# A change to a kernel

A Trainium2 kernel in raw Bass for eight cores. Each change is traced through the code before it is run; then its result is given, and at the end why.

## The inputs

From the reference program:

~~~python
D_MODEL = 1024
BATCH = 1
SEQ = 1024
DEPTH = 1
CHUNK = 64
WINDOW = 128
WIN_CHUNKS = WINDOW // CHUNK
HEAD_DIM = 64
N_Q_HEADS = 8
N_KV_HEADS = 2
Q_PER_KV = N_Q_HEADS // N_KV_HEADS
ATTN_WIDTH = N_Q_HEADS * HEAD_DIM
KV_WIDTH = N_KV_HEADS * HEAD_DIM
ROPE_THETA = 10000.0
CONV_WIDTH = D_MODEL // 2
CONV_K = 3
D_FF = 2816
FFN_RES = 0.5
ALPHA = (2.0 * DEPTH) ** 0.25
BETA = (8.0 * DEPTH) ** -0.25
LN_EPS = 1e-5
N_COND = 9
MAX_OFFSET = 1 << 14
SPLIT_Q = ATTN_WIDTH
SPLIT_K = SPLIT_Q + KV_WIDTH
SPLIT_V = SPLIT_K + KV_WIDTH
SPLIT_CB = SPLIT_V + CONV_WIDTH
SPLIT_CC = SPLIT_CB + CONV_WIDTH
SPLIT_CX = SPLIT_CC + CONV_WIDTH
SPLIT_GA = SPLIT_CX + D_MODEL
IN_WIDTH = SPLIT_GA + D_MODEL
kernel_name = "hybrid_swa_shortconv_macaron_encoder"
~~~

The reference program's inputs, by name, type and shape, before any split over the cores:

~~~text
x: float32 [1, 1024, 1024]
c: float32 [1, 1024]
positions: int32 [1, 1024]
w_cond: float32 [1, 1024, 9216]
b_cond: float32 [1, 9216]
ffn1_w1: float32 [1, 1024, 2816]
ffn1_w3: float32 [1, 1024, 2816]
ffn1_w2: float32 [1, 2816, 1024]
ln1_g: float32 [1, 1024]
ln1_b: float32 [1, 1024]
w_in: float32 [1, 1024, 4352]
attn_sinks: float32 [1, 8]
conv_w: float32 [1, 3, 512]
w_branch_attn: float32 [1, 512, 1024]
w_branch_conv: float32 [1, 512, 1024]
w_out: float32 [1, 1024, 1024]
ln2_g: float32 [1, 1024]
ln2_b: float32 [1, 1024]
ffn2_w1: float32 [1, 1024, 2816]
ffn2_w3: float32 [1, 1024, 2816]
ffn2_w2: float32 [1, 2816, 1024]
ln3_g: float32 [1, 1024]
ln3_b: float32 [1, 1024]
~~~

## The kernel

This version passes the check below. Parts that the changes do not touch are left out, as marked.

~~~python
from contextlib import ExitStack
import concourse.bass as bass
from concourse import mybir
import numpy as np
F32 = mybir.dt.float32
F32R = mybir.dt.float32r
I32 = mybir.dt.int32
ALU = mybir.AluOpType
ACT = mybir.ActivationFunctionType
AX = mybir.AxisListType
P = 128
CORES = 8
D = 1024
# ... lines 14 to 16 left out
HALO = CHUNK
KEYS = HALO + TOK
BAND = 2 * CHUNK
KD = D // P
# ... lines 21 to 24 left out
GROUP = Q_HEADS // KV_HEADS
# ... lines 26 to 37 left out
UNIT = 2048
NB = 512
RAW_SLOTS = 9
# ... lines 41 to 68 left out
MIX_PARTS = [("q", 2), ("gate_b", 2), ("kv", 1), ("gate_c", 2), ("conv_x", 2), ("ma0", 2),
             ("ma1", 2), ("mc0", 2), ("mc1", 2), ("a0", 1), ("c0", 1), ("a1", 1), ("c1", 1),
             ("out", 4)]
MIX = {}
for name_, n_ in MIX_PARTS:
    MIX[name_] = list(range(at_, at_ + n_))
# ... lines 75 to 81 left out
TAIL_PIECES = [(0, 0, 256), (0, 256, 512), (1, 0, 512), (0, 512, 768), (0, 768, 1024),
# ... lines 83 to 85 left out
SPLIT_NO = {w: i for i, w in enumerate(SPLIT)}
# ... lines 87 to 93 left out
START = [("cond", 0), ("cond", 1), ("weight", 0), ("weight", 1), ("cond", 2), ("cond", 3),
         ("weight", 2), ("weight", 3), ("cond", 4), ("cond", 5), ("weight", 4), ("weight", 5),
         ("cond", 6), ("weight", 6), ("weight", 7), ("cond", 7)]
def stream_order():
    order, c = list(START), KD
    after = {}
# ... lines 100 to 102 left out
    for part, n in (("gate_c", 0), ("gate_c", 1), ("conv_x", 0), ("conv_x", 1), ("ma0", 0),
                    ("ma0", 1), ("ma1", 0), ("mc0", 0), ("mc1", 0), ("a1", 0)):
        after[MIX[part][n]] = 1
    after[UP2[1][1]], after[UP2[3][1]], after[DOWN2[4][0]] = 1, 1, 2
    for w in range(N_START, N_WEIGHTS):
        order.append(("weight", w))
        for _ in range(after.get(w, 0)):
            order.append(("cond", c))
            c += 1
    assert c == N_COND_UNITS
    return order
# ... lines 114 to 120 stand in the diff
T_SINK = T_CONV + CONV_K * CONV_TILES
T_INV = T_SINK + Q_HEADS
T_EPS = T_INV + ROPE_HALF
T_HASHALO = T_EPS + 1
T_MASK = T_HASHALO + 1
T_EYE = T_MASK + 1
T_ALL = T_EYE + P
# ... lines 128 to 130 left out
CW3 = float(np.float32(TWO_PI - CW1 - CW2))
ROUND = float(1.5 * 2.0 ** 23)
PI_BELOW = float(np.nextafter(np.float32(np.pi), np.float32(0)))
Y = 4
YH = 6
Y_PARTS = [[(0, 512, Y), (512, 1024, Y + 1)], [(0, 512, Y), (512, 768, Y + 1), (768, 1024, 7)]]
GATE_BANK = [[0, 4] + [0] * (N_CHUNKS - 2), [2] * N_CHUNKS]
# ... lines 138 to 144 stand in the diff
               + [(k, 0, part) for k in range(4, 7) for part in range(2)]
               + [(k, 1, part) for part in range(2) for k in range(4, 7)]
               + [(7, j, part) for j in range(2) for part in range(2)],
# ... lines 148 to 153 stand in the diff
            return ctx.enter_context(nc.semaphore(name))
        at = [nc.sbuf_base + (-nc.sbuf_base) % 32]
        def place(name, shape, dt=F32, offset=None):
            size = 4 * int(np.prod(shape[1:]))
            size += (-size) % 32
            if offset is None:
                offset = at[0]
# ... lines 161 to 163 left out
        raw, _ = place("raw", [P, RAW_SLOTS, UNIT])
        w_hi, _ = place("w_hi", [P, SPLIT_SLOTS, UNIT], F32R)
        w_lo, _ = place("w_lo", [P, RAW_SLOTS, UNIT], F32R, nc.sbuf_base + (-nc.sbuf_base) % 32)
        h_a, _ = place("h_a", [P, KD, 2 * P], F32R)
        h_b, _ = place("h_b", [P, KD, P], F32R)
        h_full, _ = place("h_full", [P, KD, KEYS])
        silu_c, _ = place("silu_c", [P, D])
        xm, _ = place("xm", [P, D])
        pre, _ = place("pre", [P, D])
        ln_rows, _ = place("ln_rows", [P, N_ROWS, D])
        grow, _ = place("grow", [P, D])
        tab, _ = place("tab", [P, T_ALL])
        pos_i, _ = place("pos_i", [P, 2], I32)
        pos_f, _ = place("pos_f", [P, 2])
        mod, _ = place("mod", [P, N_COND, KD])
        base, _ = place("base", [P, 2, KD])
        coef0, _ = place("coef0", [P, 2, KD])
        coef, _ = place("coef", [P, 2, 2, KD])
        gcol, _ = place("gcol", [P, KD])
        gate_col, _ = place("gate_col", [P, 3, KD])
        stats, _ = place("stats", [P, 2, 6 * len(Y_PARTS[1])])
        mv, _ = place("mv", [P, 2, 2])
        std, _ = place("std", [P, 2, 1])
        rstd, _ = place("rstd", [P, 2, 1])
        ang, _ = place("ang", [P, 2, ROPE_HALF])
        turn, _ = place("turn", [P, 2, ROPE_HALF])
        turns, _ = place("turns", [P, 2, ROPE_HALF])
        cos_t, _ = place("cos_t", [P, 2, ROPE_HALF])
        sin_t, _ = place("sin_t", [P, 2, ROPE_HALF])
        nsin_t, _ = place("nsin_t", [P, 2, ROPE_HALF])
        soft, _ = place("soft", [P, 6, Q_HEADS])
        warm, _ = place("warm", [P, 1])
        ones, _ = place("ones", [P, P])
# ... lines 197 to 206 left out
        hi_start, _ = place("hi_start", [P, SPLIT_SLOTS, UNIT], F32R, ffn_end)
# ... lines 208 to 245 left out
        sig_c, _ = place("sig_c", [P, D], F32, t2_at)
        mg_a, _ = place("mg_a", [P, KD, P], F32R, gc_at)
        mg_b, _ = place("mg_b", [P, KD, P], F32R, gch_at)
        mg, _ = place("mg", [P, D], F32, late)
        g_t, o = place("g_t", [P, 2 * len(TAIL), P], F32, ffn_end)
        assert end <= nc.sbuf_usable_end, (end, nc.sbuf_usable_end)
        ps = ctx.enter_context(nc.psum_tensor("ps", [P, 8, NB], F32))
# ... lines 253 to 257 left out
        eye = tab[:, T_EYE:T_EYE + P]
        eye_h = tab[0:HALO, T_EYE:T_EYE + HALO]
        has_halo = tab[:, T_HASHALO:T_HASHALO + 1]
        c_one = grow[0:1, :]
        xh_first = pre[0:HALO, :]
        raw_in = [sem(f"raw_in{i}") for i in range(RAW_SLOTS)]
        tab_in, c_in = sem("tab_in"), sem("c_in")
        xm_in, xh_in, pos_in = sem("xm_in"), sem("xh_in"), sem("pos_in")
        ones_made, c_spread, x_turned, xt_read, xh_kept = (
            sem("ones_made"), sem("c_spread"), sem("x_turned"), sem("xt_read"), sem("xh_kept"))
        tail_in = [sem(f"tail_in{i}") for i in range(len(TAIL_PIECES))]
        stored = sem("stored")
        hi_done, lo_done, cond_done, unit_mm = (sem("hi_done"), sem("lo_done"), sem("cond_done"),
                                                sem("unit_mm"))
        silu_c_done = sem("silu_c_done")
        rows_mm, rows_read = sem("rows_mm"), sem("rows_read")
        coef_done, h_made, h_hi, h_ready = sem("coef_done"), sem("h_made"), sem("h_hi"), sem("h_ready")
        silu_done, gate_moved, gate_sum, silu_h_done, up_moved = (
            sem("silu_done"), sem("gate_moved"), sem("gate_sum"), sem("silu_h_done"), sem("up_moved"))
        g_done, gh_done, g_turned, g_hi, g_ready = (sem("g_done"), sem("gh_done"), sem("g_turned"),
                                                    sem("g_hi"), sem("g_ready"))
        gate_made, grow_mm, grow_ready = sem("gate_made"), sem("grow_mm"), sem("grow_ready")
        y_half, y_moved, var_done, std_done, xn_done, xn_turned = (
            sem("y_half"), sem("y_moved"), sem("var_done"), sem("std_done"), sem("xn_done"),
            sem("xn_turned"))
        varh_done, stdh_done, xnh_done, xnh_turned = (sem("varh_done"), sem("stdh_done"),
                                                      sem("xnh_done"), sem("xnh_turned"))
        hh_made, hh_ready = sem("hh_made"), sem("hh_ready")
        angles_done, trig_done = sem("angles_done"), sem("trig_done")
        q_roped, k_roped, kh_roped, v_read, kv_moved, v_halo = (
            sem("q_roped"), sem("k_roped"), sem("kh_roped"), sem("v_read"), sem("kv_moved"),
            sem("v_halo"))
        qk_turned, qk_read, scores_mm, max_done, exp_done, sums_done, prob_done = (
            sem("qk_turned"), sem("qk_read"), sem("scores_mm"), sem("max_done"),
            sem("exp_done"), sem("sums_done"), sem("prob_done"))
        prob_turned, probt_read, av_mm, at_hi, at_ready = (
            sem("prob_turned"), sem("probt_read"), sem("av_mm"), sem("at_hi"), sem("at_ready"))
        gc_read, gc_moved, cx_moved, u_done, uh_done, gb_read = (
            sem("gc_read"), sem("gc_moved"), sem("cx_moved"), sem("u_done"), sem("uh_done"),
            sem("gb_read"))
        u_turned, ut_read, tap_done, conv_done, cv_hi, cv_ready = (
            sem("u_turned"), sem("ut_read"), sem("tap_done"), sem("conv_done"), sem("cv_hi"),
# ... lines 300 to 306 stand in the diff
        def _(sp):
            def slot_free(s):
                if s >= RAW_SLOTS:
                    kind, n = STREAM[s - RAW_SLOTS]
                    if kind == "weight":
                        sp.wait_ge(unit_mm, n + 1)
                    else:
# ... lines 314 to 318 left out
            sp.dma_start(tab[:, :], table).then_inc(tab_in, 16)
            for s in range(len(STREAM) - len(TAIL)):
                load_unit(s)
                if s == 0:
                    sp.dma_start(xm[:, :], x_main).then_inc(xm_in, 16)
                    sp.dma_start(xh_first, x_halo).then_inc(xh_in, 16)
                if s == len(START):
                    sp.dma_start(pos_i[:, :], pos).then_inc(pos_in, 16)
            def tail_columns(t, lo, hi):
                return t.rearrange("p (t d) -> p t d", d=D)[:, :, lo:hi]
            for w in TAIL:
                slot_free(PLACE[("weight", w)])
            for piece, (i, lo, hi) in enumerate(TAIL_PIECES):
                s = PLACE[("weight", TAIL[i])]
                sp.dma_start(tail_columns(raw[:, s % RAW_SLOTS, :], lo, hi),
                             tail_columns(stream[s], lo, hi)).then_inc(tail_in[piece], 16)
            for n in range(2):
                cols = slice(n * NB, (n + 1) * NB)
                sp.wait_ge(y_ready, n + 1)
                sp.dma_start(out[:, cols], xm[:, cols]).then_inc(stored, 16)
            sp.wait_ge(stored, 32)
        @block.tensor
        def _(pe):
            def products(dst, a, b, hi, lo, first, last):
                pe.matmul(dst, a, hi, start=first, stop=False)
                pe.matmul(dst, b, hi, start=False, stop=False)
                return pe.matmul(dst, a, lo, start=False, stop=last)
            def halo_products(dst, a, hi, lo, first, last):
                pe.matmul(dst, a, hi, start=first, stop=False)
                return pe.matmul(dst, a, lo, start=False, stop=last)
            def split_parts(w, cols):
                return (hi_tile(w)[:, cols],
                        w_lo[:, PLACE[("weight", w)] % RAW_SLOTS, cols])
            def plain_tile(w, kk, bank, k):
                s = PLACE[("weight", w)]
                slot = s % RAW_SLOTS
                if kk == 0:
                    pe.wait_ge(raw_in[slot], 16 * (s // RAW_SLOTS + 1))
                mm = pe.matmul(ps[:, bank, :], h_full[:, k, 0:P],
                               raw[:, slot, kk * NB:(kk + 1) * NB], start=(k == 0),
                               stop=(k == KD - 1))
                if kk == UNIT // NB - 1:
                    mm.then_inc(unit_mm, 1)
            def unit_tile(units, i, kk, bank, width, a, b, halo):
# ... lines 363 to 367 left out
                hi, lo = split_parts(w, slice(kk * width, (kk + 1) * width))
                mm = products(ps[:, bank, 0:width], a[:, k, 0:P], b[:, k, :], hi, lo, first, last)
                if halo is not None:
                    mm = halo_products(ps[:, halo, 0:width], a[:, k, P:2 * P], hi, lo, first, last)
                if kk == depth - 1:
                    mm.then_inc(unit_mm, 1)
# ... lines 374 to 393 left out
            def turn_g(f, j):
# ... lines 395 to 397 left out
                for t in range(FF_CHUNKS[j] // P):
                    cols = slice(t * P, (t + 1) * P)
                    mm = pe.transpose(ps[:, TURN_BANK[f][j], cols], g[:, cols], eye)
                if f == 0:
                    for t in range(FF_CHUNKS[j] // P):
                        mm = pe.transpose(ps[:, TURN_BANK[f][j] + 1, t * HALO:(t + 1) * HALO],
                                          g_h[:, t * P:(t + 1) * P], eye_h)
                mm.then_inc(g_turned, 1)
            def down_unit(f, j, i, own=True, halo=True):
# ... lines 407 to 410 left out
                for n, (c0, c1, bank) in enumerate(Y_PARTS[f]):
                    for t in range(2):
                        tile = 2 * i + t
                        hi, lo = split_parts(w, slice(t * D + c0, t * D + c1))
                        first, last = j == 0 and tile == 0, final and t == 1
                        if own:
                            mm = products(ps[:, bank, 0:c1 - c0], g_a[:, j % 2, tile, 0:P],
                                          g_b[:, j % 2, tile, :], hi, lo, first, last)
                        if halo and f == 0:
                            mm = halo_products(ps[:, YH + n, :], g_a[:, j % 2, tile, P:2 * P],
                                               hi, lo, first, last)
                    if final and own:
                        mm.then_inc(y_half, 1)
                if f == 1 or halo:
                    mm.then_inc(unit_mm, 1)
            def tail_piece(piece):
                i, lo, hi = TAIL_PIECES[piece]
                s = PLACE[("weight", TAIL[i])]
                c0, bank = next((c0, bank) for c0, c1, bank in Y_PARTS[1] if c0 <= lo < c1)
                pe.wait_ge(g_ready, 2 * N_CHUNKS - 1 + i)
                pe.wait_ge(tail_in[piece], 16)
                for t in range(2):
                    mm = pe.matmul(ps[:, bank, lo - c0:hi - c0], g_t[:, 2 * i + t, :],
                                   raw[:, s % RAW_SLOTS, t * D + lo:t * D + hi],
                                   start=False, stop=(i == 1 and t == 1))
                return mm
# ... lines 437 to 445 left out
            def row(bank, col):
                for k in range(KD):
                    mm = pe.transpose(ps[:, bank + k // 4, (k % 4) * P:(k % 4 + 1) * P],
                                      col[:, k:k + 1].broadcast_to([P, P]), eye)
                return mm
            def gate_row(i):
                pe.wait_ge(gate_made, i + 1)
                row(GROW_BANK[i], gate_col[:, i, :]).then_inc(grow_mm, 1)
            def gate_half_row(n):
                pe.wait_ge(gate_made, 3 + n)
                for k in range(4):
                    mm = pe.transpose(ps[:, GROW_BANK[2] + n, k * P:(k + 1) * P],
# ... lines 458 to 463 stand in the diff
                def halo(bank):
                    return bank + 1 if f == 0 else None
                for k, j, part in FIRST_TILES[f]:
                    i, kk = divmod(k, UNIT // NB)
                    units, bank = ((gate[j], GATE_BANK[f][j]), (up[j], UP_BANK[f][j]))[part]
                    ready(k)
                    if units[i] in PLAIN:
                        plain_tile(units[i], kk, bank, k)
                    else:
                        unit_tile(units, i, kk, bank, NB, h_a, h_b, halo(bank))
                for j in range(first, N_CHUNKS):
# ... lines 475 to 480 left out
                    bank = GATE_BANK[f][j]
                    project(gate[j], bank, FF_CHUNKS[j], halo=halo(bank),
# ... lines 483 to 488 left out
                    bank = UP_BANK[f][j]
                    project(up[j], bank, FF_CHUNKS[j], halo=halo(bank))
# ... lines 491 to 502 left out
                            down_unit(f, i, 1)
                        turn_g(f, j)
                last = N_CHUNKS - 1
                down_unit(f, last - 1, 0, halo=False)
                turn_g(f, last)
                if f == 1:
                    last_downs()
# ... lines 510 to 518 stand in the diff
                    mm = pe.transpose(ps[:, k // 4, (k % 4) * P:(k % 4 + 1) * P],
# ... lines 520 to 527 stand in the diff
                mm = pe.matmul(ps[:, C_BANK + n, :], ones[0:1, :], c_one[:, n * NB:(n + 1) * NB],
# ... lines 529 to 536 stand in the diff
                                  xm[:, k * P:(k + 1) * P], eye)
            mm.then_inc(x_turned, 1)
            pe.wait_ge(silu_c_done, 1)
            pe.wait_ge(xh_in, 16)
            for k in range(KD):
# ... lines 542 to 556 stand in the diff
            for k in range(KD):
                mm = pe.transpose(ps[:, 2, k * HALO:(k + 1) * HALO], pre_h[:, k * P:(k + 1) * P],
                                  eye_h)
            mm.then_inc(xnh_turned, 1)
            project_plain(MIX["gate_b"], 0)
            pe.wait_ge(h_ready, KD + KD // 2)
            pe.wait_ge(hh_ready, 1)
            project(MIX["kv"], 4, 2 * P, halo=6)
# ... lines 565 to 568 left out
            for j in range(GROUP):
                pe.transpose(ps[:, 1, j * P:(j + 1) * P], q_r[:, j * P:(j + 1) * P], eye)
            pe.transpose(ps[:, 2, 0:P], k_r[:, :], eye)
            pe.transpose(ps[:, 2, P:P + HALO], k_rh[:, :], eye_h).then_inc(qk_turned, 1)
            pe.wait_ge(gb_read, 1)
            for kk in range(UNIT // NB):
                unit_tile(MIX["conv_x"], 0, kk, 3, NB, h_a, h_b, 0)
# ... lines 576 to 578 left out
            for j in range(GROUP):
                for grp in range(KV_HEADS):
                    dims = slice(grp * HEAD_DIM, (grp + 1) * HEAD_DIM)
                    for n in range(TOK // CHUNK):
                        tokens, band = (slice(n * CHUNK, n * CHUNK + CHUNK),
                                        slice(n * CHUNK, n * CHUNK + BAND))
                        mm = pe.matmul(ps[tokens, SCORE_BANK[grp], j * BAND:(j + 1) * BAND],
                                       q_t[dims, j, tokens], k_t[dims, band], start=True, stop=True)
            mm.then_inc(scores_mm, 1)
            for kk in range(UNIT // NB):
                unit_tile(MIX["conv_x"], 1, kk, 3, NB, h_a, h_b, 0)
# ... lines 590 to 592 left out
            for i in range(CONV_TILES):
                pe.transpose(ps[:, 3, i * P:(i + 1) * P], u[:, i * P:(i + 1) * P], eye)
            for i in range(CONV_TILES):
                pe.transpose(ps[:, 0, i * HALO:(i + 1) * HALO], u_h[:, i * P:(i + 1) * P], eye_h)
            for i in range(CONV_TILES):
                mm = pe.transpose(ps[:, 2, i * P:(i + 1) * P], gate_b[:, i * P:(i + 1) * P], eye)
            mm.then_inc(u_turned, 1)
# ... lines 600 to 602 left out
            for h in range(Q_HEADS):
                mm = pe.transpose(ps[:, 5 + h // GROUP, (h % GROUP) * P:(h % GROUP + 1) * P],
                                  prob[:, h, :], eye)
            mm.then_inc(prob_turned, 1)
# ... lines 607 to 609 left out
            for n, values in enumerate((v_band, v_m)):
                tokens = slice(n * CHUNK, (n + 1) * CHUNK)
                for grp in range(KV_HEADS):
                    dims = slice(grp * HEAD_DIM, (grp + 1) * HEAD_DIM)
                    heads = slice(grp * GROUP, (grp + 1) * GROUP)
                    mm = pe.matmul(ps[dims, 3, :].rearrange("p (h t) -> p h t", h=GROUP)
                                   [:, :, tokens], values[:, dims], prob_t[:, heads, tokens],
                                   start=True, stop=True)
            mm.then_inc(av_mm, 1)
# ... lines 619 to 624 left out
            project(MIX["c0"], 1, NB, cv_a, cv_b)
            project(MIX["a1"], 2, NB, at_a, at_b)
            def turn_merged(n, bank):
                pe.wait_ge(mg_done, n + 1)
                for i in range(4):
                    k = 4 * n + i
                    mm = pe.transpose(ps[:, bank, i * P:(i + 1) * P], mg[:, k * P:(k + 1) * P], eye)
                mm.then_inc(mg_turned, 1)
            def out_unit(i):
                kh, n = divmod(i, 2)
# ... lines 635 to 644 stand in the diff
            project(MIX["c1"], 3, NB, cv_a, cv_b)
# ... lines 646 to 655 stand in the diff
        @block.scalar
        def _(act):
            split = 0
            def highs(upto):
                nonlocal split
                while split < len(SPLIT) and SPLIT[split] < upto:
                    s = PLACE[("weight", SPLIT[split])]
                    act.wait_ge(raw_in[s % RAW_SLOTS], 16 * (s // RAW_SLOTS + 1))
                    if split >= N_START:
                        before = split - (SPLIT_SLOTS if split >= N_START + SPLIT_SLOTS else N_START)
                        act.wait_ge(unit_mm, SPLIT[before] + 1)
# ... lines 667 to 671 left out
            def read_g(f, j):
# ... lines 673 to 681 left out
                hi = copy(g_a[:, j % 2, 0:n, 0:P],
                          ps[:, b, 0:n * P].rearrange("p (t c) -> p t c", c=P))
                if f == 0:
                    hi = copy(g_a[:, j % 2, 0:n, P:P + HALO],
                              ps[:, b + 1, 0:n * HALO].rearrange("p (t c) -> p t c", c=HALO))
                hi.then_inc(g_hi, 1)
            def silu_gate(f, j):
                done, n, b = f * N_CHUNKS + j, FF_CHUNKS[j], GATE_BANK[f][j]
                act.wait_ge(unit_mm, FFN[f][0][j][-1] + 1)
# ... lines 691 to 697 left out
            def silu_halo(j):
# ... lines 699 to 703 left out
                act.wait_ge(unit_mm, UP1[j][-1] + 1)
# ... lines 705 to 749 left out
            def root(i, rows, var, done, std_sem):
                act.wait_ge(var, done)
                act.activation(std[rows, i, :], mv[rows, i, 1:2], ACT.Sqrt, bias=tab[rows, T_EPS:T_EPS + 1])\
                    .then_inc(std_sem, 1)
            def load_root_table():
                act.activation(warm[:, :], tab[:, T_EPS:T_EPS + 1], ACT.Sqrt)
# ... lines 756 to 763 left out
            act.activation(silu_c[:, :].rearrange("p (b n) -> p b n", b=2),
                           ps[:, C_BANK:C_BANK + 2, :], ACT.Silu).then_inc(silu_c_done, 1)
            def read_row(r):
                act.wait_ge(rows_mm, r + 1)
                b = ROW_BANK[r]
                copy(ln_rows[:, r, :].rearrange("p (b n) -> p b n", b=2), ps[:, b:b + 2, :])\
                    .then_inc(rows_read, 1)
            def first_input(k):
                act.wait_ge(coef_done, k + 1)
                act.activation(h_full[:, k, :], h_full[:, k, :], ACT.Identity,
                               bias=coef0[:, 0, k:k + 1], scale=coef0[:, 1, k:k + 1])\
# ... lines 775 to 782 stand in the diff
                     ps[:, X_BANK + n, :].rearrange("p (k t) -> p k t", k=4)).then_inc(xt_read, 1)
            act.wait_ge(x_turned, 2)
# ... lines 785 to 798 stand in the diff
                .then_inc(y_moved, 1)
            modulate(0)
            root(1, slice(0, HALO), varh_done, 1, stdh_done)
            act.wait_ge(xnh_turned, 1)
            for k in range(KD):
                act.activation(h_full[:, k, P:KEYS], ps[:, 2, k * HALO:(k + 1) * HALO], ACT.Identity,
                               bias=coef[:, 0, 1, k:k + 1], scale=coef[:, 0, 0, k:k + 1])\
                    .then_inc(hh_made, 1)
            highs(MIX["gate_c"][0] + 1)
            act.wait_ge(unit_mm, MIX["gate_b"][-1] + 1)
            copy(gate_b[:, :], ps[:, 0, :]).then_inc(gb_read, 1)
            highs(MIX["kv"][-1] + 1 + AHEAD)
            act.wait_ge(unit_mm, MIX["kv"][-1] + 1)
# ... lines 812 to 816 left out
            act.wait_ge(unit_mm, MIX["gate_c"][-1] + 1)
# ... lines 818 to 824 left out
            act.wait_ge(unit_mm, MIX["conv_x"][-1] + 1)
# ... lines 826 to 837 left out
            for i in range(CONV_TILES):
                tap = act.activation(c_t[:, i, :], u_t[:, i, 0:TOK], ACT.Copy,
                                     scale=tab[:, T_CONV + i:T_CONV + i + 1])
# ... lines 841 to 846 left out
            def sigmoid(dst, n, part, bank):
                act.wait_ge(unit_mm, MIX[part][-1] + 1)
                act.activation(dst[:, n * NB:(n + 1) * NB], ps[:, bank, :], ACT.Sigmoid)\
# ... lines 850 to 858 left out
            highs(MIX["c0"][-1] + 1)
# ... lines 860 to 864 left out
            highs(MIX["c1"][-1] + 1)
            sigmoid(sig_c, 1, "mc1", 4)
            load_root_table()
            read_gate_row(1)
            def read_merged(n, bank):
                act.wait_ge(mg_turned, n + 1)
                copy(mg_a[:, 4 * n:4 * n + 4, :], ps[:, bank, :].rearrange("p (i t) -> p i t", i=4))\
                    .then_inc(mg_hi, 1)
# ... lines 873 to 881 stand in the diff
            root(0, slice(0, P), var_done, 3, std_done)
        @block.gpsimd
        def _(pool):
            pool.memset(ones[0:1, :], 1.0).then_inc(ones_made, 1)
            pool.wait_ge(xh_in, 16)
            pool.wait_ge(unit_mm, N_START)
            pool.tensor_copy(xh[:, :], xh_first).then_inc(xh_kept, 1)
        @block.vector
        def _(dve):
            at_unit = len(START)
            step = 0
            def mark(ins):
                nonlocal step
                ins.then_inc(dve_step, 1)
                step += 1
                return step
            def after(n):
                dve.wait_ge(dve_step, n)
            def cond_unit(c):
# ... lines 901 to 903 left out
                for n, (v, k) in enumerate(cond_blocks(c)):
                    row = raw[:, slot, n * D:(n + 1) * D]
                    dve.scalar_tensor_tensor(out=row, in0=row, scalar=1.0, in1=silu_c[:, :],
                                             op0=ALU.mult, op1=ALU.mult,
                                             accum_out=mod[:, v, k:k + 1]).then_inc(cond_done, 1)
            def first_coef(k):
                dve.wait_ge(cond_done, 2 * k + 2)
                dve.tensor_tensor(coef0[:, :, k:k + 1], mod[:, 0:2, k:k + 1], base[:, :, k:k + 1],
                                  ALU.add).then_inc(coef_done, 1)
# ... lines 913 to 918 left out
            def lows(upto):
                nonlocal at_unit
                end = max([PLACE[("weight", w)] for w in range(min(upto, N_WEIGHTS))]) + 1
                while at_unit < end:
                    kind, n = STREAM[at_unit]
                    at_unit += 1
                    if kind == "cond":
# ... lines 926 to 935 left out
            def sum_gate(j):
                n = FF_CHUNKS[j]
                dve.wait_ge(gate_moved, j + 1)
                dve.tensor_tensor(gate_h[:, 0:n], ps[0:HALO, GATE_BANK[0][j] + 1, 0:n], gate_h[:, 0:n],
                                  ALU.add).then_inc(gate_sum, 1)
            def gated(f, j):
                n, done = FF_CHUNKS[j], f * N_CHUNKS + j
                dve.wait_ge(silu_done, done + 1)
                dve.wait_ge(unit_mm, FFN[f][1][j][-1] + 1)
# ... lines 945 to 956 left out
            def split_g(f, j):
# ... lines 958 to 961 left out
                lo = dve.tensor_tensor(g_b[:, s, 0:n, :],
                                       ps[:, b, 0:n * P].rearrange("p (t c) -> p t c", c=P),
                                       g_a[:, s, 0:n, 0:P].bitcast(F32), ALU.subtract)
                if f == 0:
                    lo = dve.tensor_tensor(
# ... lines 967 to 969 left out
                lo.then_inc(g_ready, 1)
            def gate_column(i, factor, first=0, end=KD):
                v = (2, 5, 8)[i]
                dve.wait_ge(cond_done, v * KD + end)
                n = mark(dve.tensor_tensor(gate_col[:, i, first:end], mod[:, v, first:end],
                                           tab[:, T_BCOND + v * KD + first:T_BCOND + v * KD + end],
                                           ALU.add))
                after(n)
                dve.tensor_scalar(gate_col[:, i, first:end], gate_col[:, i, first:end], factor, None,
                                  ALU.mult).then_inc(gate_made, 1)
            def norm_coefs(i, blocks):
                sc, sh = (4, 3) if i == 0 else (7, 6)
                gain = tab[:, T_LN + 2 * i * KD:T_LN + (2 * i + 1) * KD]
                bias = tab[:, T_LN + (2 * i + 1) * KD:T_LN + (2 * i + 2) * KD]
                dve.wait_ge(cond_done, blocks)
                col = lambda v: tab[:, T_BCOND + v * KD:T_BCOND + (v + 1) * KD]
                n = mark(dve.tensor_tensor(gcol[:, :], mod[:, sc, :], col(sc), ALU.add))
                m = mark(dve.tensor_tensor(mod[:, sh, :], mod[:, sh, :], col(sh), ALU.add))
                after(n)
                n = mark(dve.tensor_scalar(gcol[:, :], gcol[:, :], 1.0, None, ALU.add))
                after(n)
                dve.tensor_tensor(coef[:, i, 0, :], gcol[:, :], gain, ALU.mult)
                n = mark(dve.tensor_tensor(coef[:, i, 1, :], gcol[:, :], bias, ALU.mult))
                after(n)
                dve.tensor_tensor(coef[:, i, 1, :], coef[:, i, 1, :], mod[:, sh, :], ALU.add)\
                    .then_inc(coef_done, 1)
            def ffn(f):
# ... lines 997 to 1006 left out
                    split_g(f, j)
                lows(gate[first][-1] + 1 + AHEAD)
                for j in range(first, N_CHUNKS):
                    lows(gate[j][-1] + 1 + AHEAD)
                    if f == 0:
                        sum_gate(j)
                        if j == 3:
# ... lines 1014 to 1021 stand in the diff
                        dve.wait_ge(trig_done, 1)
                        mark(dve.tensor_scalar(nsin_t[:, :, :], sin_t[:, :, :], -1.0, None, ALU.mult))
                    if j == N_CHUNKS - 1:
                        lows(down[j][-1] + 1)
                        if f == 0:
                            split_g(f, j)
                    else:
# ... lines 1029 to 1033 left out
            def angles():
                dve.wait_ge(pos_in, 16)
                n = mark(dve.tensor_copy(pos_f[:, :], pos_i[:, :]))
                after(n)
                for t in range(2):
                    n = mark(dve.tensor_scalar(ang[:, t, :], tab[:, T_INV:T_INV + ROPE_HALF],
                                               pos_f[:, t:t + 1], None, ALU.mult))
                after(n)
                for quarter, dst in ((0.25, turn), (0.0, ang)):
                    n = mark(dve.tensor_scalar(turns[:, :, :], ang[:, :, :], 1.0 / TWO_PI, quarter,
                                               ALU.mult, ALU.add))
                    after(n)
                    n = mark(dve.tensor_scalar(turns[:, :, :], turns[:, :, :], ROUND, -ROUND, ALU.add,
                                               ALU.add))
                    src = ang
                    for part in (CW1, CW2, CW3):
                        after(n)
                        n = mark(dve.scalar_tensor_tensor(out=dst[:, :, :], in0=turns[:, :, :],
                                                          scalar=-part, in1=src[:, :, :],
                                                          op0=ALU.mult, op1=ALU.add))
                        src = dst
                    after(n)
                    if quarter:
                        n = mark(dve.tensor_scalar(dst[:, :, :], dst[:, :, :], quarter * TWO_PI, None,
                                                   ALU.add))
# ... lines 1059 to 1061 left out
                    if quarter:
                        after(mark(last))
                    else:
                        last.then_inc(angles_done, 1)
            def norm_sums(parts):
                for n, (lo, hi, bank, gate, ready, count) in enumerate(parts):
                    cols = slice(lo, hi)
                    dve.wait_ge(grow_ready, gate)
                    dve.wait_ge(ready, count)
                    m = mark(dve.tensor_tensor(pre[:, cols], ps[:, bank, 0:hi - lo],
                                               grow[:, cols], ALU.mult))
                    after(m)
                    m = mark(dve.scalar_tensor_tensor(out=pre[:, cols], in0=xm[:, cols], scalar=ALPHA,
                                                      in1=pre[:, cols], op0=ALU.mult, op1=ALU.add))
                    after(m)
                    m = mark(dve.bn_stats(stats[:, 0, 6 * n:6 * n + 6], pre[:, cols]))
                after(m)
                dve.bn_aggr(mv[:, 0, :], stats[:, 0, 0:6 * len(parts)]).then_inc(var_done, 1)
            def norm_apply(i):
                dve.wait_ge(std_done, i + 1)
                m = mark(dve.reciprocal(rstd[:, 0, :], std[:, 0, :]))
                after(m)
                dve.tensor_scalar(pre[:, :], pre[:, :], mv[:, 0, 0:1], rstd[:, 0, :], ALU.subtract,
                                  ALU.mult).then_inc(xn_done, 1)
            def split_norm(i):
                for n in range(KD // 2):
                    ks = slice(2 * n, 2 * n + 2)
                    dve.wait_ge(h_made, KD * (i + 1) + 2 * n + 2)
                    m = mark(dve.tensor_copy(h_a[:, ks, 0:P], h_full[:, ks, 0:P]))
# ... lines 1091 to 1101 stand in the diff
                a = t1[rows, 0:heads * HEAD_DIM].rearrange("p (h d) -> p h d", d=ROPE_HALF)
                b = t2[rows, 0:heads * HEAD_DIM].rearrange("p (h s d) -> p h s d", h=heads, s=2)
                def over(table, times):
                    return table[rows, t, :].unsqueeze(1).broadcast_to([n, times, ROPE_HALF])
                dve.tensor_tensor(a, src.rearrange("p (h d) -> p h d", d=ROPE_HALF),
                                  over(cos_t, 2 * heads), ALU.mult)
                dve.tensor_tensor(b[:, :, 0, :], halves[:, :, 1, :], over(nsin_t, heads), ALU.mult)
                m = mark(dve.tensor_tensor(b[:, :, 1, :], halves[:, :, 0, :], over(sin_t, heads),
                                           ALU.mult))
                after(m)
                dve.tensor_tensor(dst, t1[rows, 0:heads * HEAD_DIM], t2[rows, 0:heads * HEAD_DIM],
                                  ALU.add).then_inc(done, 1)
            dve.wait_ge(tab_in, 16)
            dve.tensor_copy(base[:, 0, :], tab[:, T_BCOND:T_BCOND + KD])
            dve.tensor_scalar(base[:, 1, :], tab[:, T_BCOND + KD:T_BCOND + 2 * KD], 1.0, None, ALU.add)
            n = mark(dve.tensor_scalar(soft[:, 2, :], tab[:, T_SINK:T_SINK + Q_HEADS], -1.0, None,
                                       ALU.mult))
            after(n)
            dve.wait_ge(silu_c_done, 1)
            halves = [slice(n * NB, (n + 1) * NB) for n in range(2)]
            made = []
            for kind, n in START:
                if kind == "cond":
# ... lines 1125 to 1128 left out
                made = [n] if kind == "cond" else []
                if kind == "weight":
# ... lines 1131 to 1137 left out
            norm_sums([(*Y_PARTS[0][n], 1, y_half, 1 + n) for n in range(2)])
            own = slice(0, HALO)
# ... lines 1140 to 1142 left out
            n = mark(dve.tensor_tensor(banks, ps[own, YH:YH + 2, :], banks, ALU.add))
            after(n)
            n = mark(dve.tensor_tensor(y_s[:, :], y_s[:, :], grow[own, :], ALU.mult))
            after(n)
            n = mark(dve.scalar_tensor_tensor(out=pre_h[:, :], in0=xh[:, :], scalar=ALPHA,
                                              in1=y_s[:, :], op0=ALU.mult, op1=ALU.add))
            after(n)
            for i in range(2):
                n = mark(dve.bn_stats(stats[own, 1, 6 * i:6 * i + 6], pre_h[:, i * NB:(i + 1) * NB]))
# ... lines 1152 to 1156 left out
            dve.tensor_scalar(pre_h[:, :], pre_h[:, :], mv[own, 1, 0:1], rstd[own, 1, :],
                              ALU.subtract, ALU.mult).then_inc(xnh_done, 1)
            split_norm(0)
            dve.wait_ge(unit_mm, MIX["q"][-1] + 1)
# ... lines 1161 to 1168 left out
            dve.wait_ge(unit_mm, MIX["kv"][-1] + 1)
# ... lines 1170 to 1173 left out
            dve.tensor_tensor(k_h[:, :], ps[own, 6, 0:P], kv_s[:, 0:P], ALU.add).then_inc(v_halo, 1)
# ... lines 1175 to 1179 left out
            dve.tensor_tensor(gc_h[:, :], ps[own, 7, :], gc_s[:, :], ALU.add).then_inc(gc_read, 1)
# ... lines 1181 to 1194 left out
            dve.wait_ge(unit_mm, MIX["conv_x"][-1] + 1)
            dve.wait_ge(gc_read, 2)
            dve.tensor_tensor(u[:, :], ps[:, 3, :], gate_c[:, :], ALU.mult).then_inc(u_done, 1)
# ... lines 1198 to 1200 left out
            dve.tensor_tensor(u_h[:, :], u_h[:, :], gc_h[:, :], ALU.mult).then_inc(uh_done, 1)
            lows(MIX["ma1"][0] + 1)
            dve.wait_ge(exp_done, 1)
            n = mark(dve.tensor_tensor(soft[:, 0, :], soft[:, 4, :], soft[:, 5, :], ALU.add))
# ... lines 1205 to 1207 left out
            dve.tensor_scalar(u_t[:, :, 0:CONV_K - 1],
                              ps[:, 0, 0:CONV_TILES * HALO].rearrange("p (i t) -> p i t", t=HALO)
                              [:, :, HALO - CONV_K + 1:HALO], has_halo, None, ALU.mult)\
                .then_inc(ut_read, 1)
            dve.wait_ge(tap_done, 1)
            for tap in range(1, CONV_K):
                for i in range(CONV_TILES):
                    col = T_CONV + tap * CONV_TILES + i
                    n = mark(dve.scalar_tensor_tensor(out=c_t[:, i, :], in0=u_t[:, i, tap:tap + TOK],
                                                      scalar=tab[:, col:col + 1], in1=c_t[:, i, :],
                                                      op0=ALU.mult, op1=ALU.add))
                after(n)
            dve.tensor_tensor(c_t[:, :, :], c_t[:, :, :],
                              ps[:, 2, :].rearrange("p (i t) -> p i t", i=CONV_TILES), ALU.mult)\
# ... lines 1222 to 1227 left out
            residual(0)
            lows(MIX["c0"][-1] + 1)
# ... lines 1230 to 1232 left out
            def merge(n, a, a_bank, c, c_bank):
                cols = slice(n * NB, (n + 1) * NB)
                dve.wait_ge(sig_done, 3 + n)
                dve.wait_ge(unit_mm, MIX[a][-1] + 1)
                dve.tensor_tensor(mg[:, cols], sig_a[:, cols], ps[:, a_bank, :], ALU.mult)
                dve.wait_ge(unit_mm, MIX[c][-1] + 1)
                m = mark(dve.tensor_tensor(mg_t[:, :], sig_c[:, cols], ps[:, c_bank, :], ALU.mult))
                after(m)
                dve.tensor_tensor(mg[:, cols], mg[:, cols], mg_t[:, :], ALU.add).then_inc(mg_done, 1)
            def split_merged(n, bank):
                dve.wait_ge(mg_hi, n + 1)
                dve.tensor_tensor(mg_b[:, 4 * n:4 * n + 4, :],
                                  ps[:, bank, :].rearrange("p (i t) -> p i t", i=4),
                                  mg_a[:, 4 * n:4 * n + 4, :].bitcast(F32), ALU.subtract).then_inc(mg_ready, 1)
            lows(MIX["c1"][-1] + 1)
            merge(0, "a0", 7, "c0", 1)
            lows(MIX["out"][0] + 1)
            split_merged(0, 0)
            merge(1, "a1", 2, "c1", 3)
            lows(MIX["out"][1] + 1)
# ... lines 1253 to 1259 stand in the diff
            norm_sums([(lo, hi, bank, 3 + lo // NB, y_half, 3 + n)
                       for n, (lo, hi, bank) in enumerate(Y_PARTS[1])])
            dve.wait_ge(var_done, 3)
            for cols in halves:
                dve.scalar_tensor_tensor(out=pre[:, cols], in0=pre[:, cols], scalar=mv[:, 0, 0:1],
                                         in1=ln_rows[:, 4, cols], op0=ALU.subtract, op1=ALU.mult)
            dve.wait_ge(std_done, 3)
            m = mark(dve.reciprocal(rstd[:, 0, :], std[:, 0, :]))
            after(m)
            for cols in halves:
                dve.scalar_tensor_tensor(out=xm[:, cols], in0=pre[:, cols], scalar=rstd[:, 0, :],
                                         in1=ln_rows[:, 5, cols], op0=ALU.mult, op1=ALU.add)\
                    .then_inc(y_ready, 1)
# ... lines 1273 to 1276 left out
def ffn_weights(w1, w3, w2, together):
# ... lines 1278 to 1281 left out
    down = np.split(w2.reshape(-1, 2, P, D).transpose(0, 2, 1, 3).reshape(-1, P, UNIT),
                    np.cumsum([n // (2 * P) for n in FF_CHUNKS])[:-1])
    units = []
    pairs = [part[j] for j in range(together) for part in (gate, up)]
    units += [x for group in zip(*pairs) for x in group]
# ... lines 1287 to 1291 left out
def mixer_weights(w_in, w_attn, w_conv, w_out):
# ... lines 1293 to 1295 left out
    ends = np.cumsum([ATTN_WIDTH, 2 * kv, CONV_WIDTH, CONV_WIDTH, CONV_WIDTH, D])
# ... lines 1297 to 1299 left out
    for part, width in ((q[:, pair], NB), (gate_b, NB), (kv_w, 2 * P), (gate_c, NB), (conv_x, NB),
                        (merge_a, NB), (merge_c, NB)):
        for chunk in tiles(part, width):
# ... lines 1303 to 1315 left out
    for s, (kind, n) in enumerate(STREAM):
# ... lines 1317 to 1326 left out
    for core in range(CORES):
# ... lines 1328 to 1351 left out
~~~

## The check

Each version is built for the chip and then run in the instruction-level simulator with its race detector on. The run must end, and the outputs must be finite and agree with the reference within bounds. A version can fail by a data race, a semaphore race, a deadlock, NaN or inf, wrong values, a read of memory that it has not written, or a refusal by the build. The simulator fills memory that was never written with NaN and refuses most reads of bytes that still belong to an earlier tile. The race detector takes semaphore waits and drains, with what follows from them, as order. Queue order serves between TensorE's matmuls and transposes, except in the row-tile case below; on another engine it does not order a compute instruction's write after an earlier compute instruction's read, whatever the distance. It also counts as data races, when nothing orders them, two engines on one PSUM bank and 32-partition quadrant, reads included; two matmuls from different row tiles of one tiling mode into one bank and quadrant; and two Pool instructions in which different Q7 cores both read or both write the same 16 partitions, the cores being counted from each operand's start partition. A wait on an engine's compute instruction covers its earlier compute instructions. Most reads of SBUF or PSUM bytes last written under another tensor's name are refused, padding included.

## Change 1, to the kernel above

~~~diff
--- before.py
+++ after.py
@@ -114,7 +114,6 @@
 STREAM = stream_order()
 PLACE = {u: s for s, u in enumerate(STREAM)}
 N_ROWS = 6
-ROWS_AFTER = {-1: [0, 1], 0: [2, 3], 2: [4, 5]}
 T_BCOND = 0
 T_LN = T_BCOND + N_COND * KD
 T_CONV = T_LN + N_ROWS * KD
@@ -138,7 +137,8 @@
 UP_BANK = [[2, 6] + [2] * (N_CHUNKS - 2), [3] * N_CHUNKS]
 TURN_BANK = [UP_BANK[0], [6] * N_CHUNKS]
 SCORE_BANK = [4, 6]
-ROW_BANK = [0, 2, 0, 2, 0, 2]
+WARM_BANK = 6
+ROW_BANK = [2, 0, 0, 0, 2, 2]
 C_BANK, X_BANK, XH_BANK = 6, 4, 6
 FIRST_TILES = [[(k, 0, part) for k in range(4) for part in range(2)]
                + [(k, 1, part) for part in range(2) for k in range(4)]
@@ -148,6 +148,7 @@
                [(k, 0, part) for k in range(KD) for part in range(2)]]
 GATE_ROW_CHUNK = [4, N_CHUNKS - 1]
 GROW_BANK = [0, 5, 0]
+RESIDUAL_CHUNKS = [2, 3]
 def encoder_block(nc, stream, c_row, x_t, x_main, x_halo, table, pos, out):
     with ExitStack() as ctx:
         def sem(name):
@@ -300,7 +301,7 @@
             sem("cv_ready"))
         sig_done, mg_done, mg_turned, mg_hi, mg_ready = (
             sem("sig_done"), sem("mg_done"), sem("mg_turned"), sem("mg_hi"), sem("mg_ready"))
-        y_ready = sem("y_ready")
+        y_ready, out_part = sem("y_ready"), sem("out_part")
         dve_step = sem("dve_step")
         block = ctx.enter_context(nc.Block())
         @block.sync
@@ -458,6 +459,8 @@
                                       gate_col[:, 2, 4 * n + k:4 * n + k + 1].broadcast_to([P, P]),
                                       eye)
                 mm.then_inc(grow_mm, 1)
+            def ln_row(r):
+                row(ROW_BANK[r], tab[:, T_LN + r * KD:T_LN + (r + 1) * KD]).then_inc(rows_mm, 1)
             def ffn(f, ready):
                 gate, up, down = FFN[f]
                 done, first = f * N_CHUNKS, TOGETHER[f]
@@ -510,9 +513,14 @@
                 else:
                     down_unit(f, last - 1, 1, halo=False)
                     down_unit(f, last, 0, halo=False)
+                    ln_row(0)
+                    ln_row(1)
                     down_unit(f, last - 1, 0, own=False)
                     down_unit(f, last - 1, 1, own=False)
                     down_unit(f, last, 0, own=False)
+            def keep_warm(times):
+                for _ in range(times):
+                    pe.matmul(ps[:, WARM_BANK, :], eye, silu_c[:, 0:NB], start=True, stop=True)
             def turn_norm(i):
                 pe.wait_ge(xn_done, i + 1)
                 for k in range(KD):
@@ -520,8 +528,6 @@
                                       pre[:, k * P:(k + 1) * P], eye)
                     if k % 4 == 3:
                         mm.then_inc(xn_turned, 1)
-            def ln_row(r):
-                row(ROW_BANK[r], tab[:, T_LN + r * KD:T_LN + (r + 1) * KD]).then_inc(rows_mm, 1)
             pe.wait_ge(ones_made, 1)
             pe.wait_ge(c_in, 16)
             for n in range(2):
@@ -529,8 +535,6 @@
                                start=True, stop=True)
             mm.then_inc(c_spread, 1)
             pe.wait_ge(tab_in, 16)
-            ln_row(0)
-            ln_row(1)
             pe.wait_ge(xm_in, 16)
             for k in range(KD):
                 mm = pe.transpose(ps[:, X_BANK + k // 4, (k % 4) * P:(k % 4 + 1) * P],
@@ -542,15 +546,12 @@
                 mm = pe.transpose(ps[:, XH_BANK, k * HALO:(k + 1) * HALO],
                                   xh_first[:, k * P:(k + 1) * P], eye_h)
             mm.then_inc(x_turned, 1)
-            for r in range(2, N_ROWS):
-                pe.wait_ge(rows_read, r - 1)
-                ln_row(r)
             pe.wait_ge(xt_read, 3)
             pe.wait_ge(raw_in[PLACE[("weight", 0)]], 16)
             for _ in range(WARM_UP):
                 pe.matmul(ps[:, UP_BANK[0][1], :], eye, silu_c[:, 0:NB], start=True, stop=True)
-            pe.wait_ge(rows_read, N_ROWS)
             ffn(0, lambda k: pe.wait_ge(h_ready, k + 1))
+            pe.wait_ge(rows_read, 2)
             turn_norm(0)
             project_plain(MIX["q"], 3, ready=lambda k: pe.wait_ge(h_made, KD + k + 1))
             pe.wait_ge(xnh_done, 1)
@@ -635,10 +636,14 @@
                 w = MIX["out"][i]
                 pe.wait_ge(mg_ready, kh + 1)
                 pe.wait_ge(lo_done, SPLIT_NO[w] + 1)
-                for kk in range(4):
-                    hi, lo = split_parts(w, slice(kk * NB, (kk + 1) * NB))
-                    mm = products(ps[:, Y + n, :], mg_a[:, 4 * kh + kk, :], mg_b[:, 4 * kh + kk, :],
-                                  hi, lo, kh == 0 and kk == 0, kh == 1 and kk == 3)
+                for c0, c1, bank in Y_PARTS[1][:1] if n == 0 else Y_PARTS[1][1:]:
+                    for kk in range(4):
+                        hi, lo = split_parts(w, slice(kk * NB + c0 % NB, kk * NB + c0 % NB + c1 - c0))
+                        mm = products(ps[:, bank, 0:c1 - c0], mg_a[:, 4 * kh + kk, :],
+                                      mg_b[:, 4 * kh + kk, :], hi, lo, kh == 0 and kk == 0,
+                                      kh == 1 and kk == 3)
+                    if i == 3 and c1 < D:
+                        mm.then_inc(out_part, 1)
                 mm.then_inc(unit_mm, 1)
             pe.wait_ge(sig_done, 3)
             turn_merged(0, 0)
@@ -646,10 +651,19 @@
             pe.wait_ge(sig_done, 4)
             pe.wait_ge(grow_ready, 2)
             out_unit(0)
+            ln_row(2)
             turn_merged(1, 6)
-            for i in range(1, 4):
-                out_unit(i)
+            out_unit(1)
+            pe.wait_ge(rows_read, 3)
+            ln_row(3)
+            out_unit(2)
+            ln_row(4)
+            out_unit(3)
+            pe.wait_ge(rows_read, 5)
+            ln_row(5)
+            keep_warm(1)
             turn_norm(1)
+            pe.wait_ge(rows_read, N_ROWS)
             ready = {**{k: (h_made, 2 * KD + k + 1) for k in range(KD // 2)},
                      **{k: (h_ready, KD + KD // 2 + k // 2 + 1) for k in range(KD // 2, KD)}}
             ffn(1, lambda k: pe.wait_ge(*ready[k]))
@@ -775,8 +789,6 @@
                     .then_inc(h_made, 1)
                 act.wait_ge(h_made, k + 1)
                 copy(h_a[:, k, 0:KEYS], h_full[:, k, :]).then_inc(h_hi, 1)
-            for r in ROWS_AFTER[-1]:
-                read_row(r)
             act.wait_ge(x_turned, 1)
             for n in range(2):
                 copy(h_full[:, 4 * n:4 * n + 4, 0:P],
@@ -785,14 +797,14 @@
             copy(h_full[:, :, P:KEYS], ps[:, XH_BANK, :].rearrange("p (k t) -> p k t", k=KD))\
                 .then_inc(xt_read, 1)
             act.wait_ge(xt_read, 3)
-            for step, (kind, n) in enumerate(START):
+            for kind, n in START:
                 if kind == "cond":
                     first_input(n)
                 else:
                     highs(n + 1)
-                for r in ROWS_AFTER.get(step, []):
-                    read_row(r)
             ffn(0)
+            read_row(0)
+            read_row(1)
             root(0, slice(0, P), var_done, 1, std_done)
             act.wait_ge(unit_mm, DOWN1[-1][-1] + 1)
             copy(y_s[:, :].rearrange("p (b n) -> p b n", b=2), ps[HALO:P, YH:YH + 2, :])\
@@ -873,9 +885,13 @@
             highs(MIX["a1"][-1] + 1 + AHEAD)
             read_merged(0, 0)
             highs(MIX["out"][0] + 1 + AHEAD)
+            read_row(2)
             read_merged(1, 6)
             highs(MIX["out"][-1] + 1 + AHEAD)
+            read_row(3)
+            read_row(4)
             root(0, slice(0, P), var_done, 2, std_done)
+            read_row(5)
             modulate(1)
             ffn(1)
             read_half_row(1)
@@ -1014,8 +1030,8 @@
                             angles()
                     if j == GATE_ROW_CHUNK[f]:
                         gate_column(2 * f, FFN_RES, 0, KD if f == 0 else KD // 2)
-                    if f == 1 and j == 3:
-                        residual(1)
+                    if f == 1 and j in RESIDUAL_CHUNKS:
+                        residual(1, halves[RESIDUAL_CHUNKS.index(j)])
                     lows(up[j][-1] + 1 + (1 if f == 1 and j == N_CHUNKS - 1 else AHEAD))
                     gated(f, j)
                     if f == 0 and j == 4:
@@ -1091,11 +1107,13 @@
                     after(m)
                     dve.tensor_tensor(h_b[:, ks, :], h_full[:, ks, 0:P], h_a[:, ks, 0:P].bitcast(F32),
                                       ALU.subtract).then_inc(h_ready, 1)
-            def residual(i):
+            def residual(i, cols=slice(0, D)):
                 dve.wait_ge(xn_done, i + 1)
-                m = mark(dve.tensor_tensor(xm[:, :], pre[:, :], ln_rows[:, 2 * i, :], ALU.mult))
+                dve.wait_ge(rows_read, 2 * i + 2)
+                m = mark(dve.tensor_tensor(xm[:, cols], pre[:, cols], ln_rows[:, 2 * i, cols],
+                                           ALU.mult))
                 after(m)
-                mark(dve.tensor_tensor(xm[:, :], xm[:, :], ln_rows[:, 2 * i + 1, :], ALU.add))
+                mark(dve.tensor_tensor(xm[:, cols], xm[:, cols], ln_rows[:, 2 * i + 1, cols], ALU.add))
             def rope(src, dst, rows, t, heads, done):
                 n = rows.stop
                 halves = src.rearrange("p (h s d) -> p h s d", h=heads, s=2)
@@ -1253,7 +1271,9 @@
             split_merged(1, 6)
             norm_coefs(1, 64)
             lows(MIX["out"][-1] + 1 + AHEAD)
-            norm_sums([(*Y_PARTS[0][n], 2, unit_mm, MIX["out"][2 + n] + 1) for n in range(2)])
+            norm_sums([(*part, 2, *ready) for part, ready in
+                       zip(Y_PARTS[1], ((unit_mm, MIX["out"][2] + 1), (out_part, 1),
+                                        (unit_mm, MIX["out"][3] + 1)))])
             norm_apply(1)
             split_norm(1)
             ffn(1)
~~~

### Trace

1. Hunks in order:
- `ROWS_AFTER` goes.
- `ROW_BANK` becomes [2,0,0,0,2,2]; `WARM_BANK` is 6; `RESIDUAL_CHUNKS` is [2,3].
- A new semaphore `out_part` appears.
- `ln_row` moves above `ffn`. Rows 0 and 1 are now issued inside the f=0 tail.
- `keep_warm` writes bank 6 from `eye` and `silu_c`.
- The prologue loses all rows and the wait `rows_read` >= N_ROWS.
- `rows_read` >= 2 now stands before `turn_norm(0)`.
- `out_unit` splits n=1 over banks 5 and 7.
- Rows 2 to 5 are interleaved with the out units, with waits of 3, 5 and 6.
- ACT moves its `read_row` calls.
- DVE halves `residual(1)`, adds a `rows_read` wait, and gives `norm_sums` three parts.

2. Removed prologue waits. Which buffers did `rows_read` >= N_ROWS protect? Only banks 0 to 3, which held rows and now hold nothing before `ffn(0)`. Bank 6 in the warm-up is still guarded by `xt_read` 3 (XH_BANK) and `silu_c_done` 1 (C_BANK). Banks 4 and 5 (X_BANK) are guarded by `xt_read` 3. `tab_in` is still waited on by PE before `ln_row` reads `tab`.

3. Rows 0 and 1. `row(2, ...)` writes banks 2 and 3, and `row(0, ...)` writes banks 0 and 1. The last chunk's turn uses TURN_BANK[0][last] = 2 plus 3, read by ACT `read_g` and then by DVE `split_g`, which increments `g_ready`. `down_unit(f, last, 0, halo=False)` stands just before and consumes that `g_a`/`g_b`; its wait is in lines 407-410, left out. With that chain the bank 2/3 readers are finished. Banks 0 and 1 held the last gate, whose readers (`silu_gate`, `sum_gate`) produce the same g, so they finish earlier.

4. Could the gate row in GROW_BANK[0] = 0 still be being read from banks 0 and 1? Its PE issue point and ACT read are in left-out lines. The column is made at j = 4, and later gate projections use bank 0 as well if a chunk follows, so a read wait would be needed there. The printed lines do not decide this fully; it remains a residual risk.

5. Readers of rows 0 and 1. ACT runs `ffn(0)`, `read_row(0)` (rows_mm >= 1) and `read_row(1)` (rows_mm >= 2). Meanwhile PE goes on with halo downs in banks 6 and 7, and DVE reads banks 4 and 5. No bank is shared. PE waits for `rows_read` 2 before `turn_norm(0)` writes banks 0 and 1, and q writes bank 3 afterwards. ACT then takes `root` and the `y_s` copy. The row reads depend on DVE through PE and through what stands ahead of them on ACT, but that DVE work does not wait for rows 0 and 1, so no cycle appears.

6. `out_unit` by hand.
- i=0: n=0, part (0,512,4), kk columns kk*512 to +512, start at kk=0.
- i=1: part (512,768) reads kk*512+0 to +256 into bank 5; part (768,1024) reads kk*512+256 to +512 into bank 7. Each starts at kk=0 in its own bank, so neither `first_mm` clears the other's bits (the Trainium skill, PSUM page: the zero region is one 2 KiB bank).
- i=2 stops bank 4.
- i=3: the first part has c1=768 < 1024, so its last matmul increments `out_part`; the last part's matmul increments `unit_mm`. There is one `unit_mm` increment per unit, and the weights columns are right.

7. Bank 7 is new here. Its earlier reader is `merge(0, "a0", 7, ...)` on DVE. `turn_merged(1, 6)` waits for `mg_done` 2 before `out_unit(1)`, which closes it. Bank 5 held gate row 1 (GROW_BANK[1] = 5, so banks 5 and 6); `grow_ready` >= 2 stands before `out_unit(0)`.

8. Rows 2 to 5 on PE.
- `ln_row(2)`, banks 0 and 1: bank 0 was read by `read_merged(0,0)` and `split_merged(0,0)`, and `out_unit(0)` waited for `mg_ready` 1. Bank 1 (c0) is covered by `mg_done` 1.
- `ln_row(3)`, same banks, after `rows_read` 3.
- `ln_row(4)`, banks 2 and 3: a1 and c1 were read by `merge(1)`, covered by `mg_done` 2.
- `ln_row(5)` after `rows_read` 5.
- `turn_norm(1)` writes banks 0 and 1; `read_row(3)` is covered by the 5. `read_row(5)` may run beside it, but on banks 2 and 3.
- `rows_read` >= 6 comes before `ffn(1)`, which starts in banks 2 and 3.

9. `keep_warm(1)` writes bank 6. Its readers were `read_merged(1,6)` and `split_merged(1,6)`; `out_unit(2)` waited for `mg_ready` 2. `silu_c` has its own placement, and condition units up to DOWN2 still multiply by it, so its bytes remain those ACT wrote; PE waited for `silu_c_done`.

10. Deadlock question. ACT: `read_row(2)` needs rows_mm 3, issued after `out_unit(0)`, which needs DVE `split_merged(0,0)`, fed by the earlier `read_merged(0,0)`. `read_merged(1,6)` needs `mg_done` 2, with nothing behind ACT. `highs(MIX["out"][-1] + 1 + AHEAD)` stands before `read_row(3)` and may need out units complete. PE requires only `rows_read` 3 through `out_unit(3)`, already given by `read_row(2)`. Then `read_row(3)`, `read_row(4)` give 5, PE issues row 5, and ACT passes `root` (var_done 2, from DVE and PE only) to `read_row(5)`. `turn_norm(1)` needs `std_done` 2 through DVE, issued before row 5 is read. No cycle.

11. `norm_sums`. Tuples are (lo, hi, bank, 2, semaphore, count): (0,512,4, unit_mm, out[2]+1), (512,768,5, out_part, 1), (768,1024,7, unit_mm, out[3]+1). DVE reading bank 4 or 5 meets PE in 5/7 or 7 only: bank 5 is read after its last matmul. `stats` is 6*3 wide, enough. Bank 7 is rewritten in `ffn(1)` only after `xn_done` 2.

12. Residuals. i=0 waits for `rows_read` 2 and i=1 for 4: rows 0/1 and 2/3. `halves` is bound before `ffn` is called; `rope` has its own local. j=2 does columns 0-512 and j=3 does 512-1024, both inside the f=1 loop, whose first tiles name only j=0. The `xm` adds are marked, and the final `norm_sums` waits on later `dve_step` values before reusing those columns: its first op reads `ps` and `grow` and writes `pre`, whose residual read was waited by `after(m)`; the `xm` read follows another `after`. Rows 4 and 5 are written by ACT before modulate(1), so DVE's `h_made` waits order them.

13. Weighing. Every new write has a closing wait. The riskiest is the new use of bank 7, closed by `turn_merged(1, 6)` waiting for `mg_done` 2. The one thing not fully visible is the gate row in banks 0 and 1 before `ln_row(1)`; if that were unordered, a data race would come first. The forecast is that the version passes.

Verdict before the run: it passes the check (chance of passing: 84 in 100).

### Result

The version passed the check.

## Why change 1 passed

A near version failed with a data race:

~~~text
PsumBankConflict: PSUM bank conflict (core 0): DVE READ(ps) and the earlier PE WRITE(ps) both use PSUM bank 7, partitions 0-31, and nothing orders them: the earlier instruction is PE instruction #1203 and engine DVE is only synchronized with PE instructions through #1187.
Prior Instruction I-1782 :  PE Matmult out=[dt.float32@ps_set+3968:[[4096, 128], [1, 128]]] in=[dt.float32@tab_60_set+175:[[303, 128], [1, 128]], dt.float32@tab_60_set+119:[[303, 128], [0, 128]]] start_tensor_calc=True stop_tensor_calc=True is_transpose=True tile_size=(128, 128) tile_position=(0, 0)  update:S[rows_mm]++1
[cut]
~~~

From that version to this one:

~~~diff
--- before.py
+++ after.py
@@ -138,5 +138,6 @@
 TURN_BANK = [UP_BANK[0], [6] * N_CHUNKS]
 SCORE_BANK = [4, 6]
-ROW_BANK = [2, 0, 0, 0, 2, 6]
+WARM_BANK = 6
+ROW_BANK = [2, 0, 0, 0, 2, 2]
 C_BANK, X_BANK, XH_BANK = 6, 4, 6
 FIRST_TILES = [[(k, 0, part) for k in range(4) for part in range(2)]
@@ -518,4 +519,7 @@
                     down_unit(f, last - 1, 1, own=False)
                     down_unit(f, last, 0, own=False)
+            def keep_warm(times):
+                for _ in range(times):
+                    pe.matmul(ps[:, WARM_BANK, :], eye, silu_c[:, 0:NB], start=True, stop=True)
             def turn_norm(i):
                 pe.wait_ge(xn_done, i + 1)
@@ -654,8 +658,9 @@
             ln_row(3)
             out_unit(2)
+            ln_row(4)
             out_unit(3)
-            ln_row(4)
+            pe.wait_ge(rows_read, 5)
             ln_row(5)
-            pe.wait_ge(rows_read, 4)
+            keep_warm(1)
             turn_norm(1)
             pe.wait_ge(rows_read, N_ROWS)
@@ -885,6 +890,6 @@
             highs(MIX["out"][-1] + 1 + AHEAD)
             read_row(3)
+            read_row(4)
             root(0, slice(0, P), var_done, 2, std_done)
-            read_row(4)
             read_row(5)
             modulate(1)
~~~

The narrowest place is the moment after `out_unit(3)`. Its last matmul raises `unit_mm`, and DVE's `norm_sums` then reads `ps` bank 7 for columns 768 to 1024, while PE goes on to `ln_row(5)` after a wait for `rows_read` 5 alone, which ACT's row reads raise. No wait holds PE until DVE's read ends, so row 5 must stay out of banks 4, 5 and 7. `ROW_BANK = [2, 0, 0, 0, 2, 2]` does this: `row` covers `bank + k // 4`, so row 5 fills banks 2 and 3.

The near version had 6 as the last entry, which gives banks 6 and 7. The message's write starts at element 3968 = 7·512 + 384, the last quarter of bank 7. Its `tab` column 119 = 72 + 5·8 + 7 is row 5, k = 7. PE #1187 is sixteen instructions before #1203: eight transposes each for rows 4 and 5. So DVE was synchronised only through `out_unit(3)`. The DVE read is likely the third `norm_sums` part.

Sharing banks 2 and 3 with row 4 is closed by `pe.wait_ge(rows_read, 5)`. `keep_warm(1)` uses bank 6, which `norm_sums` does not read. The deciding rule, from the message and the Trainium skill's PSUM page, is that two engines on one bank and quadrant need an order.

On a chip. No chip run of this version is shown, and a pass in the simulator leaves that open.

The trace in hindsight. The forecast was right. Steps 8 and 11 together decide it: row 5 sits in banks 2 and 3 after `rows_read` 5, while DVE reads banks 4, 5 and 7. Step 9 clears bank 6. Step 11 is too narrow where it says that DVE's reads of banks 4 and 5 meet PE "in 5/7 or 7 only": PE may also be writing rows 4 and 5 in banks 2 and 3 and `keep_warm(1)` in bank 6, which are harmless because those banks are different ones.

Step 13 says "Every new write has a closing wait"; step 4 had left the order of the gate row in banks 0 and 1 undecided, on left-out lines, so the printed lines do not show that. The pass settles that doubt for the simulator. Step 13 also ranks bank 7 as riskiest for its earlier reader; the near run shows the exposed side is the later DVE read. Step 3 leans on left-out waits of `down_unit`.

To carry over. When a filler PE write is placed after the matmul that releases another engine's PSUM read, list every bank that the write spans, including `bank + 1`, against the banks that reader is about to use.
